# A change to a kernel

A Trainium2 kernel in Tile. Each change is traced through the code before it is run; then its result is given, and at the end why.

## The inputs

From the reference program:

~~~python
D_MODEL = 1024
BATCH = 1
SEQ = 512
DEPTH = 2
GRID_W = 64
CTX_LEN = 256
HEAD_DIM = 64
N_HEADS = D_MODEL // HEAD_DIM
HEADS_A = N_HEADS // 2
HEADS_B = N_HEADS - HEADS_A
GQA_GROUP = 4
KV_A = HEADS_A // GQA_GROUP
KV_B = HEADS_B // GQA_GROUP
WINDOW = 128
Q_BLOCK = 128
HEADS_C = D_MODEL // (2 * HEAD_DIM)
FFN_HIDDEN = ((8 * D_MODEL // 3 + 255) // 256) * 256
ROPE_THETA = 10000.0
EPS = 1e-6
NEG_INF = -1e30
N_EVEN = (DEPTH + 1) // 2
N_ODD = DEPTH // 2
EVEN_IN = (HEADS_A + 2 * KV_A + HEADS_B + 2 * KV_B) * HEAD_DIM
EVEN_OUT = (HEADS_A + HEADS_B) * HEAD_DIM
ODD_IN = 3 * 2 * HEADS_C * HEAD_DIM
ODD_OUT = HEADS_C * 2 * HEAD_DIM
kernel_name = "hybrid_dit_window_axial_diff_prefix"
_drawn_inputs = setup_inputs
def setup_inputs(seed: int = 0) -> dict:
    key = jax.random.key(seed)
    ks = jax.random.split(key, 26)
    f32 = jnp.float32
    def nrm(k, shape, s):
        return jax.random.normal(k, shape, f32) * s
    def gain(k, shape):
        return 1.0 + 0.02 * jax.random.normal(k, shape, f32)
    D, F, d = D_MODEL, FFN_HIDDEN, HEAD_DIM
    return {
        "x": nrm(ks[0], (BATCH, SEQ, D), 1.0),
        "c": nrm(ks[1], (BATCH, D), 1.0),
        "ctx": nrm(ks[2], (BATCH, CTX_LEN, D), 1.0),
        "c_ctx": nrm(ks[3], (D,), 1.0),
        "mod_w": nrm(ks[4], (DEPTH, D, 6 * D), 0.5 * D ** -0.5),
        "mod_b": nrm(ks[5], (DEPTH, 6 * D), 0.02),
        "norm_mix_w": gain(ks[6], (DEPTH, D)),
        "norm_ffn_w": gain(ks[7], (DEPTH, D)),
        "ev_w_in": nrm(ks[8], (N_EVEN, D, EVEN_IN), D ** -0.5),
        "ev_w_out": nrm(ks[9], (N_EVEN, EVEN_OUT, D), EVEN_OUT ** -0.5),
        "ev_qn_a": gain(ks[10], (N_EVEN, d)),
        "ev_kn_a": gain(ks[11], (N_EVEN, d)),
        "ev_qn_b": gain(ks[12], (N_EVEN, d)),
        "ev_kn_b": gain(ks[13], (N_EVEN, d)),
        "ev_sink_a": nrm(ks[14], (N_EVEN, HEADS_A), 0.5),
        "od_w_in": nrm(ks[15], (N_ODD, D, ODD_IN), D ** -0.5),
        "od_w_out": nrm(ks[16], (N_ODD, ODD_OUT, D), ODD_OUT ** -0.5),
        "od_qn": gain(ks[17], (N_ODD, d)),
        "od_kn": gain(ks[18], (N_ODD, d)),
        "od_lq1": nrm(ks[19], (N_ODD, d), 0.1),
        "od_lk1": nrm(ks[20], (N_ODD, d), 0.1),
        "od_lq2": nrm(ks[21], (N_ODD, d), 0.1),
        "od_lk2": nrm(ks[22], (N_ODD, d), 0.1),
        "od_subln": gain(ks[23], (N_ODD, 2 * d)),
        "ffn_w_in": nrm(ks[24], (DEPTH, D, 2 * F), D ** -0.5),
        "ffn_w_out": nrm(ks[25], (DEPTH, F, D), F ** -0.5),
    }
def setup_inputs(seed=0):
    import zlib
    import numpy as np
    out = dict(_drawn_inputs(seed))
    spreads = {}
    factors = {'norm_mix_w': 8.0,
     'norm_ffn_w': 6.625,
     'ev_qn_a': 8.0,
     'ev_kn_a': 8.0,
     'ev_qn_b': 8.0,
     'ev_kn_b': 8.0,
     'ev_sink_a': 8.0,
     'od_qn': 8.0,
     'od_kn': 8.0,
     'od_lq1': 8.0,
     'od_lk1': 8.0,
     'od_lq2': 37.516,
     'od_lk2': 8.0,
     'od_subln': 197.35}
    for name, (base, spread) in spreads.items():
        noise = np.random.default_rng([zlib.crc32(name.encode()), seed]).standard_normal(out[name].shape)
        drawn = base * np.exp(spread * noise) if base else spread * noise
        out[name] = __import__('jax').numpy.asarray(drawn.astype(out[name].dtype))
    for name, factor in factors.items():
        out[name] = (out[name] * factor).astype(out[name].dtype)
    return out
~~~

## The kernel

This version passes the check below.

~~~python
import math
from contextlib import ExitStack
import numpy as np
import concourse.bass as bass
import concourse.tile as tile
from concourse import mybir
from concourse._compat import with_exitstack
F32 = mybir.dt.float32
F32R = mybir.dt.float32r
BF16 = mybir.dt.bfloat16
AF = mybir.ActivationFunctionType
ALU = mybir.AluOpType
AX = mybir.AxisListType
AP = bass.AP
P = 128
D = 1024
KT = D // P
SEQ = 512
CTX = 256
NT = (SEQ + CTX) // P
NTX = SEQ // P
TOK = SEQ + CTX
HD = 64
FFN = 2816
NF = FFN // P
EPS = 1e-6
NEG = -1e30
GRID_W = 64
THETA = 10000.0
CTX_FIRST = (4, 5, 0, 1, 2, 3)
WB0, WB1 = 5, 5
MODS = (0, 1, 1, 2)
LAM_INIT = 0.8 - 0.6 * math.exp(-0.3)
C_ID, C_S2, C_MK, C_ONE = 0, 128, 130, 386
C_N = C_ONE + 128
def swap_pairs(ap):
    dims = [list(d) for d in ap.ap]
    step, n = dims[-1]
    return AP(ap.tensor, ap.offset + step, dims[:-1] + [[2 * step, n // 2], [-step, 2]])
def bc(ap, pos, n):
    dims = [list(d) for d in ap.ap]
    return AP(ap.tensor, ap.offset, dims[:pos] + [[0, n]] + dims[pos:])
def dram_rows(ap, n=P):
    return AP(ap.tensor, ap.offset, [[0, n]] + [list(d) for d in ap.ap])
@with_exitstack
def backbone(es: ExitStack, tc: tile.TileContext, x, c, ctx, c_ctx, mod_w, mod_b, norm_mix_w, norm_ffn_w,
             ev_w_in, ev_w_out, ev_qn_a, ev_kn_a, ev_qn_b, ev_kn_b, ev_sink_a,
             od_w_in, od_w_out, od_qn, od_kn, od_lq1, od_lk1, od_lq2, od_lk2, od_subln,
             ffn_w_in, ffn_w_out, consts, rope, out):
    nc = tc.nc
    PSUM = bass.MemoryType.PSUM
    cp = es.enter_context(tc.tile_pool(name="cp", bufs=1))
    keep = es.enter_context(tc.tile_pool(name="keep", bufs=1))
    small = es.enter_context(tc.tile_pool(name="small", bufs=6))
    p_sc = es.enter_context(tc.tile_pool(name="p_sc", bufs=2, space=PSUM))
    p_1 = es.enter_context(tc.tile_pool(name="p_1", bufs=1, space=PSUM))
    turn = {"acc": 0, "tr": 0}
    def phase_pool(name, side="left"):
        return tc.tile_pool(name=name, bufs=1, side=side, reuse_waits="tile")
    class Pool:
        def __init__(self, name, side="left"):
            self.cm = phase_pool(name, side)
            self.pool = self.cm.__enter__()
        def close(self):
            self.cm.__exit__(None, None, None)
    def raw_tile(shape, name):
        return keep.tile(shape, F32, name=name, tag="raw", bufs=2)
    def acc_tile(name, n=512, one=None):
        if one is None:
            one = turn["acc"] = 1 - turn["acc"]
        return p_1.tile([P, 512], F32, name=name, tag=f"acc{one}")[:, :n]
    def tr_tile(name, shape, dt=F32, one=None):
        if one is None:
            one = turn["tr"] = 1 - turn["tr"]
        return p_1.tile(shape, dt, name=name, tag=f"tr{one}")
    def f32(ap):
        return ap.bitcast(F32)
    cst = cp.tile([P, C_N], F32, name="cst")
    nc.sync.dma_start(cst, consts)
    rows = cp.tile([48, P], F32, name="rows")
    nc.scalar.dma_start(rows[0:8, :], c.rearrange("o (k p) -> (o k) p", p=P))
    nc.scalar.dma_start(rows[8:16, :], c_ctx.rearrange("(k p) -> k p", p=P))
    nc.scalar.dma_start(rows[16:32, :], norm_mix_w.rearrange("l (k p) -> (l k) p", p=P))
    nc.scalar.dma_start(rows[32:48, :], norm_ffn_w.rearrange("l (k p) -> (l k) p", p=P))
    brows = cp.tile([96, P], F32, name="brows")
    nc.scalar.dma_start(brows, mod_b.rearrange("l (k p) -> (l k) p", p=P))
    ident = cst[:, C_ID:C_ID + P]
    identr = cp.tile([P, P], F32R, name="identr")
    nc.scalar.copy(identr, ident)
    identb = cp.tile([P, P], BF16, name="identb")
    nc.scalar.copy(identb, ident)
    maskb = cp.tile([P, 2, P], BF16, name="maskb")
    nc.scalar.copy(maskb.rearrange("p a b -> p (a b)"), cst[:, C_MK:C_MK + 2 * P])
    neghalf = cp.tile([P, 8], F32, name="neghalf")
    nc.gpsimd.memset(neghalf, -0.5)
    nc.scalar.activation(rows[0:16, :], rows[0:16, :], AF.Silu)
    pcol = tr_tile("pcol", [P, 48])
    nc.tensor.transpose(pcol, rows, ident[0:48, 0:48])
    cols = cp.tile([P, 48], F32, name="cols")
    nc.vector.tensor_copy(cols, pcol)
    pb = tr_tile("pb", [P, 96])
    nc.tensor.transpose(pb, brows, ident[0:96, 0:96])
    bcol = cp.tile([P, 2, 6, KT], F32, name="bcol")
    nc.vector.tensor_copy(bcol.rearrange("p l j k -> p (l j k)"), pb)
    s_pad = cp.tile([P, KT, 32], F32, name="s_pad")
    nc.gpsimd.memset(s_pad, 0.0)
    nc.vector.tensor_copy(s_pad[:, :, 0:2], cols[:, 0:16].rearrange("p (i k) -> p k i", i=2))
    sel2 = cst[:, C_S2:C_S2 + 2]
    def rsqrt(ss, n, inv, tag):
        r = small.tile([P, n], F32, name="rs_" + tag, tag="rs_" + tag)
        nc.gpsimd.tensor_scalar(r, ss, inv, EPS, ALU.mult, ALU.add)
        nc.gpsimd.tensor_tensor(r, r, neghalf[:, :n], ALU.pow)
        return r
    modc = [cp.tile([P, 6, KT, 2], F32, name=f"modc{l}") for l in range(2)]
    aff = [cp.tile([P, 2, KT, 2], F32, name=f"aff{l}") for l in range(2)]
    def mod_chunk(l, part, n, width, pieces, new_tile, pool, bank, wide=None):
        c0 = part * D + n * width
        ps = p_1.tile([P, width], F32, name="mod", tag=bank) if wide is None else \
            wide.tile([P, 1024], F32, name="mod", tag="sc")[:, :width]
        kp = KT // pieces
        for pc in range(pieces):
            w = new_tile([P, kp, width], "modw")
            nc.sync.dma_start(
                w, mod_w[l, pc * kp * P:(pc + 1) * kp * P, c0:c0 + width].rearrange("(j p) n -> p j n", p=P))
            for a in range(kp):
                k = pc * kp + a
                j = k % 4
                nc.tensor.matmul(ps[32 * j:32 * j + 32, :], s_pad[:, k, :], w[:, a, :],
                                 start=k < 4, stop=k >= 4, tile_position=(0, 32 * j))
        r = pool.tile([P, width], F32, name="modr", tag="modr", bufs=2)
        nc.scalar.copy(r, ps)
        nb = width // P
        k0, k1 = n * nb, (n + 1) * nb
        pc2 = p_1.tile([P, nb, 2], F32, name="modcol", tag=bank)
        for b in range(nb):
            nc.tensor.matmul(pc2[:, b, :], r[:, b * P:(b + 1) * P], sel2, start=True, stop=True)
        nc.vector.tensor_tensor(modc[l][:, part, k0:k1, :], pc2, bc(bcol[:, l, part, k0:k1], 2, 2), ALU.add)
        if part in (1, 4):
            f = 0 if part == 1 else 1
            w0 = 16 + 16 * f + 8 * l
            nc.vector.scalar_tensor_tensor(aff[l][:, f, k0:k1], modc[l][:, part, k0:k1], 1.0,
                                           bc(cols[:, w0 + k0:w0 + k1], 2, 2), ALU.add, ALU.mult)
    def gate_rows(l, part, pool, n):
        res = []
        for i in range(n):
            g = pool.tile([P, D], F32, name=f"g{i}", tag=f"g{i}")
            for h in range(2):
                ps = acc_tile("gps")
                for k in range(4):
                    col = modc[l][:, part, 4 * h + k, i:i + 1]
                    nc.tensor.matmul(ps[:, k * P:(k + 1) * P], col.to_broadcast([P, P]), ident,
                                     start=True, stop=True)
                nc.scalar.copy(g[:, h * 512:(h + 1) * 512], ps)
            res.append(g)
        return res
    hT = [keep.tile([P, KT, TOK], F32R, name="hThi", tag="hThi"),
          keep.tile([P, KT, TOK], F32R, name="hTlo", tag="hTlo")]
    def norm_hT(t, xt, l, f, pool):
        i = 0 if t < NTX else 1
        h = pool.tile([P, D], F32, name="nh", tag="nh", bufs=1)
        ss = small.tile([P, 1], F32, name="nss", tag="nss")
        nc.scalar.activation(h, xt, AF.Square, accum_out=ss)
        r = rsqrt(ss, 1, 1.0 / D, "n")
        nc.scalar.activation(h, xt, AF.Copy, scale=r)
        hc = pool.tile([P, KT, P], F32, name="nhc", tag="nhc", bufs=1)
        for g in range(2):
            pt = tr_tile("npt", [P, 4, P], one=1)
            for k in range(4):
                nc.tensor.transpose(pt[:, k, :], h[:, (4 * g + k) * P:(4 * g + k + 1) * P], ident)
            for k in range(4):
                kk = 4 * g + k
                nc.vector.tensor_scalar(hc[:, kk, :], pt[:, k, :], aff[l][:, f, kk, i:i + 1],
                                        modc[l][:, 3 * f, kk, i:i + 1], ALU.mult, ALU.add)
        hi = hT[0][:, :, t * P:(t + 1) * P]
        nc.scalar.copy(hi, hc)
        nc.vector.tensor_sub(hT[1][:, :, t * P:(t + 1) * P], hc, f32(hi))
    def unit(pool, views, shape, bufs, name, sub=None):
        raw = raw_tile(shape, name + "r")
        for dst, src in views(raw):
            nc.sync.dma_start(dst, src)
        hi = pool.tile(shape, F32R, name=name + "h", tag="whi", bufs=bufs)
        lo = pool.tile(shape, F32R, name=name + "l", tag="wlo", bufs=bufs)
        nc.scalar.copy(hi, raw)
        (sub or nc.vector).tensor_sub(lo, raw, f32(hi))
        return hi, lo
    def load_x(t):
        xt = keep.tile([P, D], F32, name=f"x{t}", tag="xo", bufs=6)
        src = x[0, t * P:(t + 1) * P, :] if t < NTX else ctx[0, (t - NTX) * P:(t - NTX + 1) * P, :]
        nc.sync.dma_start(xt, src)
        return xt
    def rope_raw(pool):
        rp = pool.tile([P, NTX, 2, HD], F32, name="rp", tag="rp")
        nc.sync.dma_start(rp, rope)
        return rp
    def rope_tables(pool, rp, wq, wk):
        w = pool.tile([P, 2, HD], F32, name="rw", tag="rw")
        nc.sync.dma_start(w[:, 0, :], dram_rows(wq))
        nc.sync.dma_start(w[:, 1, :], dram_rows(wk))
        nc.vector.tensor_scalar(w[:, 0, :], w[:, 0, :], HD ** -0.5, None, ALU.mult)
        tb = pool.tile([P, 2, NTX, 2, HD], F32, name="rt", tag="rt")
        for j in range(2):
            nc.vector.tensor_tensor(tb[:, j, :, 0, :], rp[:, :, 0, :], bc(w[:, j, :], 1, NTX), ALU.mult)
            sw = swap_pairs(w[:, j, :])
            nc.vector.tensor_tensor(tb[:, j, :, 1, :].rearrange("p t (a b) -> p t a b", b=2),
                                    rp[:, :, 1, :].rearrange("p t (a b) -> p t a b", b=2),
                                    bc(sw, 1, NTX), ALU.mult)
        return w, tb
    def qk_norm_rope(ps, nq, nk, t, w, tb, pool):
        n = nq + nk
        sq = pool.tile([P, n * HD], F32, name="sq", tag="qz", bufs=2)
        nc.scalar.activation(sq, ps[:, :n * HD], AF.Square)
        ss = small.tile([P, n], F32, name="qss", tag="qss")
        nc.vector.tensor_reduce(ss, sq.rearrange("p (h d) -> p h d", d=HD), AX.X, ALU.add)
        r = rsqrt(ss, n, 1.0 / HD, "q")
        y = pool.tile([P, n, HD], F32, name="qy", tag="qy", bufs=2)
        nc.vector.tensor_tensor(y, ps[:, :n * HD].rearrange("p (h d) -> p h d", d=HD), bc(r, 2, HD), ALU.mult)
        parts = [(0, 0, nq), (1, nq, nk)]
        parts = [p for p in parts if p[2]]
        if t >= NTX:
            for j, h0, m in parts:
                nc.vector.tensor_tensor(y[:, h0:h0 + m], y[:, h0:h0 + m], bc(w[:, j, :], 1, m), ALU.mult)
            return y
        z = pool.tile([P, n, HD], F32, name="qz", tag="qz", bufs=2)
        for j, h0, m in parts:
            sn = tb[:, j, t, 1, :].rearrange("p (a b) -> p a b", b=2)
            ys = y[:, h0:h0 + m].rearrange("p h d -> p (h d)")
            for hh in range(1):
                nc.vector.tensor_tensor(
                    z[:, h0:h0 + m].rearrange("p h (a b) -> p h a b", b=2),
                    swap_pairs(y[:, h0:h0 + m]), bc(sn, 1, m), ALU.mult)
            nc.vector.tensor_tensor(y[:, h0:h0 + m], y[:, h0:h0 + m], bc(tb[:, j, t, 0, :], 1, m), ALU.mult)
        nc.vector.tensor_add(y, y, z)
        return y
    def project(ps, t, ws, c0, c1):
        hs = [hT[j][:, :, t * P:(t + 1) * P] for j in range(2)]
        for k in range(KT):
            whi, wlo = ws[k // 2]
            a, b = whi[:, k % 2, c0:c1], wlo[:, k % 2, c0:c1]
            nc.tensor.matmul(ps, hs[0][:, k, :], a, start=k == 0, stop=False)
            nc.tensor.matmul(ps, hs[0][:, k, :], b, start=False, stop=False)
            nc.tensor.matmul(ps, hs[1][:, k, :], a, start=False, stop=k == KT - 1)
    def residual(xt, ps, g, n, pool):
        tmp = pool.tile([P, 512], F32, name="rtmp", tag="rtmp", bufs=2)
        nc.vector.tensor_mul(tmp, ps, g[:, n * 512:(n + 1) * 512])
        nc.vector.tensor_add(xt[:, n * 512:(n + 1) * 512], xt[:, n * 512:(n + 1) * 512], tmp)
    def split(pool, src, shape, tag, bufs):
        hi = pool.tile(shape, F32R, name=tag + "h", tag=tag + "h", bufs=bufs)
        lo = pool.tile(shape, F32R, name=tag + "l", tag=tag + "l", bufs=bufs)
        nc.scalar.copy(hi, src)
        nc.vector.tensor_sub(lo, src, f32(hi))
        return hi, lo
    def transposed_probs(Pt, heads, tiles, pool):
        res = []
        per = 4 // heads
        for g0 in range(0, len(tiles), per):
            grp = tiles[g0:g0 + per]
            m = len(grp)
            pt = tr_tile("ppt", [P, per, heads, P], one=1)
            for a, kc in enumerate(grp):
                for hh in range(heads):
                    nc.tensor.transpose(pt[:, a, hh, :], Pt[:, hh, kc * P:(kc + 1) * P], ident)
            hi, lo = split(pool, pt[:, :m], [P, m, heads, P], "PT", 2)
            for a in range(m):
                res.append((hi[:, a], lo[:, a]))
        return res
    def in_proj0(b, tabs, wp, st, qp):
        qc, kc, vc = ((b * 256, 512 + 64 * b, 640 + 64 * b) if b < 2 else
                      (768 + (b - 2) * 256, 1280 + 64 * (b - 2), 1408 + 64 * (b - 2)))
        if b % 2 == 0:
            tabs[b // 2] = rope_tables(wp, tabs["rp"], *((ev_qn_a[0], ev_kn_a[0]) if b < 2 else (ev_qn_b[0], ev_kn_b[0])))
        w, tb = tabs[b // 2]
        ws = []
        for u in range(4):
            def views(raw, u=u):
                for c0, c1, s in ((0, 256, qc), (256, 320, kc), (320, 384, vc)):
                    yield raw[:, :, c0:c1], ev_w_in[0, u * 256:(u + 1) * 256, s:s + c1 - c0].rearrange(
                        "(j p) n -> p j n", p=P)
            ws.append(unit(wp, views, [P, 2, 384], WB0, "wi", nc.gpsimd if b else nc.vector))
        kT = st.tile([P, 2, TOK], F32R, name="kT", tag="kT", bufs=2)
        vv = st.tile([P, NT, 2, HD], F32R, name="vv", tag="vv", bufs=2)
        qs = {}
        yield qs, kT, vv
        for t in CTX_FIRST:
            ps = acc_tile("inps", 384, one=0)
            project(ps, t, ws, 0, 384)
            raw = wp.tile([P, 384], F32, name="qkv", tag="qkv", bufs=2)
            nc.scalar.copy(raw, ps)
            nc.scalar.copy(vv[:, t, 0, :], raw[:, 320:384])
            nc.gpsimd.tensor_sub(vv[:, t, 1, :], raw[:, 320:384], f32(vv[:, t, 0, :]))
            y = qk_norm_rope(raw, 4, 1, t, w, tb, wp)
            qd = wp.tile([P, 4, 2, HD], F32R, name="qd", tag="qd")
            nc.scalar.copy(qd[:, :, 0, :], y[:, 0:4])
            nc.vector.tensor_sub(qd[:, :, 1, :], y[:, 0:4], f32(qd[:, :, 0, :]))
            kd = wp.tile([P, 2, 2, HD], F32R, name="kd", tag="kd")
            kb = bc(y[:, 4, :], 1, 2)
            nc.scalar.copy(kd[:, 0], kb)
            nc.gpsimd.tensor_sub(kd[:, 1], kb, f32(kd[:, 0]))
            pt = tr_tile("qpt", [P, 4, P], F32R, one=0)
            for h in range(4):
                nc.tensor.transpose(pt[:, h, :], qd[:, h].rearrange("p a d -> p (a d)"), identr)
            qt = qp.tile([P, 4, P], F32R, name="qt", tag="qt", bufs=4 if qp is wp else 6)
            nc.scalar.copy(qt, f32(pt))
            qs[t] = qt
            pk = tr_tile("kpt", [P, 2, P], F32R, one=0)
            for j in range(2):
                nc.tensor.transpose(pk[:, j, :], kd[:, j].rearrange("p a d -> p (a d)"), identr)
            nc.scalar.copy(kT[:, :, t * P:(t + 1) * P], f32(pk))
            yield
    def attend0(b, t, state, o_t, sink, negsink, mp):
        qs, kT, vv = state
        isA = b < 2
        if t >= NTX:
            xt0, nx = 0, 0
        elif isA:
            xt0 = max(t - 1, 0)
            nx = min(t + 2, NTX) - xt0
        else:
            xt0, nx = 0, NTX
        n = CTX + nx * P
        vt = [4, 5] + list(range(xt0, xt0 + nx))
        for hp in range(2):
            Pt = mp.tile([P, 2, TOK], F32, name="Pt", tag="Pt", bufs=2)
            mx = small.tile([P, 2], F32, name="mx", tag="mx")
            nm = small.tile([P, 2], F32, name="nm", tag="nm")
            sm = small.tile([P, 2], F32, name="sm", tag="sm")
            hs = 4 * b + 2 * hp
            for hh in range(2):
                sc = p_sc.tile([P, 1024], F32, name="sc", tag="sc")
                q = qs[t][:, 2 * hp + hh, :]
                nc.tensor.matmul(sc[:, 256:512], q, kT[:, 0, SEQ:TOK], start=True, stop=False)
                nc.tensor.matmul(sc[:, 256:512], q, kT[:, 1, SEQ:TOK], start=False, stop=True)
                if nx:
                    k0, k1 = xt0 * P, (xt0 + nx) * P
                    masks = []
                    if isA and t > 0:
                        masks.append((t - 1 - xt0, 0))
                    if isA and t < NTX - 1:
                        masks.append((t + 1 - xt0, 1))
                    so = sc[:, 512:512 + nx * P]
                    nc.tensor.matmul(so, q, kT[:, 0, k0:k1], start=True, stop=False)
                    nc.tensor.matmul(so, q, kT[:, 1, k0:k1], start=False, stop=not masks)
                    for a, (kk, mk) in enumerate(masks):
                        nc.tensor.matmul(so[:, kk * P:(kk + 1) * P], identb, maskb[:, mk, :],
                                         start=False, stop=a == len(masks) - 1)
                s = sc[:, 256:256 + n]
                c1 = slice(hh, hh + 1)
                if isA:
                    nc.vector.tensor_reduce(mx[:, c1], s, AX.X, ALU.max)
                    nc.vector.scalar_tensor_tensor(nm[:, c1], mx[:, c1], -1.0, negsink[:, hs + hh:hs + hh + 1],
                                                   ALU.mult, ALU.min)
                else:
                    nc.vector.tensor_reduce(nm[:, c1], s, AX.X, ALU.max, negate=True)
                nc.scalar.activation(Pt[:, hh, :n], s, AF.Exp, bias=nm[:, c1], accum_out=sm[:, c1])
            if isA:
                es_ = small.tile([P, 2], F32, name="es", tag="es")
                nc.gpsimd.tensor_add(es_, nm, sink[:, hs:hs + 2])
                nc.scalar.activation(es_, es_, AF.Exp)
            if isA:
                nc.vector.tensor_add(sm, sm, es_)
            rc = small.tile([P, 2], F32, name="rc", tag="rc")
            nc.vector.reciprocal(rc, sm)
            nc.scalar.activation(Pt[:, 0, :n], Pt[:, 0, :n], AF.Copy, scale=rc[:, 0:1])
            nc.gpsimd.tensor_scalar(Pt[:, 1, :n], Pt[:, 1, :n], rc[:, 1:2], None, ALU.mult)
            PT = transposed_probs(Pt, 2, list(range(n // P)), mp)
            av = acc_tile("av", 256, one=1)
            for a, (hi, lo) in enumerate(PT):
                v = vv[:, vt[a]].rearrange("p a d -> p (a d)")
                nc.tensor.matmul(av, v, hi.rearrange("p h q -> p (h q)"), start=a == 0, stop=False)
                nc.tensor.matmul(av, v, lo.rearrange("p h q -> p (h q)"), start=False, stop=a == len(PT) - 1)
            kt = 2 * b + hp
            tmp = mp.tile([P, P], F32, name="otmp", tag="otmp", bufs=2)
            nc.scalar.copy(tmp[0:64, :], av[64:128, 0:P])
            nc.scalar.copy(tmp[64:128, :], av[0:64, P:2 * P])
            nc.vector.tensor_add(o_t[t][0:64, kt, :], av[0:64, 0:P], tmp[0:64, :])
            nc.vector.tensor_add(o_t[t][64:128, kt, :], av[64:128, P:2 * P], tmp[64:128, :])
    def neg_lambda(mp):
        lqk = mp.tile([HD, 4], F32, name="lqk")
        for j, a in enumerate((od_lq1, od_lk1, od_lq2, od_lk2)):
            nc.sync.dma_start(lqk[:, j:j + 1], a.rearrange("o d -> d o"))
        lpr = mp.tile([HD, 2], F32, name="lpr")
        l3 = lqk.rearrange("p (a b) -> p a b", b=2)
        nc.vector.tensor_tensor(lpr, l3[:, :, 0], l3[:, :, 1], ALU.mult)
        lps = acc_tile("lps", 2, one=1)
        nc.tensor.matmul(lps, cst[0:HD, C_ONE:C_ONE + P], lpr, start=True, stop=True)
        lex = mp.tile([P, 2], F32, name="lex")
        nc.scalar.activation(lex, lps, AF.Exp)
        nlam = mp.tile([P, 1], F32, name="nlam")
        nc.vector.tensor_tensor(nlam, lex[:, 1:2], lex[:, 0:1], ALU.subtract)
        nc.vector.tensor_scalar(nlam, nlam, -LAM_INIT, None, ALU.add)
        return nlam
    def in_proj1(h, tabs, wp, st):
        w, tb = tabs
        ws = []
        for u in range(4):
            def views(raw, u=u):
                for j in range(3):
                    yield raw[:, :, j * P:(j + 1) * P], od_w_in[
                        0, u * 256:(u + 1) * 256, j * D + h * P:j * D + (h + 1) * P].rearrange(
                        "(j p) n -> p j n", p=P)
            ws.append(unit(wp, views, [P, 2, 384], WB1, "wi", nc.gpsimd if h else nc.vector))
        kT = st.tile([P, 2, TOK], F32R, name="kT", tag="kT")
        vv = st.tile([P, NT, 2, P], F32R, name="vv", tag="vv")
        qs = {}
        yield qs, kT, vv
        for t in CTX_FIRST:
            nq = 2 if t < NTX else 0
            n = 384 if nq else 256
            ps = acc_tile("inps", n, one=0)
            project(ps, t, ws, 384 - n, 384)
            raw = wp.tile([P, 384], F32, name="qkv", tag="qkv", bufs=2)
            nc.scalar.copy(raw[:, :n], ps)
            v = raw[:, n - P:n]
            nc.scalar.copy(vv[:, t, 0, :], v)
            nc.gpsimd.tensor_sub(vv[:, t, 1, :], v, f32(vv[:, t, 0, :]))
            y = qk_norm_rope(raw, nq, 2, t, w, tb, wp)
            if nq:
                qd = wp.tile([P, 2, 2, 2, HD], F32R, name="qd", tag="qd")
                yb = bc(y[:, 0:2], 2, 2)
                nc.scalar.copy(qd[:, 0], yb)
                nc.vector.tensor_sub(qd[:, 1], yb, f32(qd[:, 0]))
                pt = tr_tile("qpt", [P, 2, 2, P], F32R, one=0)
                for j in range(2):
                    for a in range(2):
                        nc.tensor.transpose(pt[:, j, a, :], qd[:, j, a].rearrange("p a d -> p (a d)"), identr)
                qt = st.tile([P, 2, 2, P], F32R, name="qt", tag="qt", bufs=4)
                nc.scalar.copy(qt, f32(pt))
                qs[t] = qt
            kd = wp.tile([P, 2, 2, HD], F32R, name="kd", tag="kd")
            nc.scalar.copy(kd[:, :, 0, :], y[:, nq:nq + 2])
            nc.gpsimd.tensor_sub(kd[:, :, 1, :], y[:, nq:nq + 2], f32(kd[:, :, 0, :]))
            pk = tr_tile("kpt", [P, 2, P], F32R, one=0)
            for a in range(2):
                nc.tensor.transpose(pk[:, a, :], kd[:, a].rearrange("p a d -> p (a d)"), identr)
            nc.scalar.copy(kT[:, :, t * P:(t + 1) * P], f32(pk))
            yield
    def attend1(h, t, state, o_t, nlam, subln, mp):
        qs, kT, vv = state
        mx = small.tile([P, 2], F32, name="mx", tag="mx")
        sm = small.tile([P, 2], F32, name="sm", tag="sm")
        E = []
        for a in range(2):
            sc = p_sc.tile([P, 1024], F32, name="sc", tag="sc")
            for s0, k0, k1 in ((256, SEQ, TOK), (512, 0, SEQ)):
                so = sc[:, s0:s0 + k1 - k0]
                nc.tensor.matmul(so, qs[t][:, 0, a, :], kT[:, a, k0:k1], start=True, stop=False)
                nc.tensor.matmul(so, qs[t][:, 1, a, :], kT[:, a, k0:k1], start=False, stop=True)
            s = sc[:, 256:256 + TOK]
            nc.vector.tensor_reduce(mx[:, a:a + 1], s, AX.X, ALU.max, negate=True)
            e = mp.tile([P, 1, TOK], F32, name="e", tag="e", bufs=4)
            nc.scalar.activation(e[:, 0], s, AF.Exp, bias=mx[:, a:a + 1], accum_out=sm[:, a:a + 1])
            E.append(e)
        rc = small.tile([P, 2], F32, name="rc", tag="rc")
        nc.vector.reciprocal(rc, sm)
        rt = small.tile([P, 1], F32, name="rt", tag="rt")
        nc.vector.scalar_tensor_tensor(rt, sm[:, 0:1], nlam, rc[:, 1:2], ALU.mult, ALU.mult)
        nc.vector.scalar_tensor_tensor(E[0][:, 0], E[1][:, 0], rt, E[0][:, 0], ALU.mult, ALU.add)
        PT = transposed_probs(E[0], 1, list(range(NT)), mp)
        av = acc_tile("av", 256, one=1)
        vt = [4, 5, 0, 1, 2, 3]
        for a, (hi, lo) in enumerate(PT):
            v = vv[:, vt[a]].rearrange("p a d -> p (a d)")
            nc.tensor.matmul(av, hi[:, 0], v, start=a == 0, stop=False)
            nc.tensor.matmul(av, lo[:, 0], v, start=False, stop=a == len(PT) - 1)
        o1 = mp.tile([P, P], F32, name="o1", tag="o1", bufs=2)
        nc.scalar.activation(o1, av[:, P:2 * P], AF.Copy, scale=rc[:, 0:1])
        oc = o_t[t][:, h * P:(h + 1) * P]
        nc.vector.scalar_tensor_tensor(oc, av[:, 0:P], rc[:, 0:1], o1, ALU.mult, ALU.add)
        ss = small.tile([P, 1], F32, name="oss", tag="oss")
        nc.scalar.activation(o1, oc, AF.Square, accum_out=ss)
        r = rsqrt(ss, 1, 1.0 / P, "o")
        nc.vector.scalar_tensor_tensor(oc, oc, r, subln, ALU.mult, ALU.mult)
    def out_units(wp, w_out):
        ws = []
        for k in range(KT):
            def views(raw, k=k):
                yield raw, w_out[0, k * P:(k + 1) * P, :]
            ws.append(unit(wp, views, [P, D], 8, "wo"))
        return ws
    def out_proj(l, ws, o_t, xs, ntok, op):
        g = gate_rows(l, 2, op, 2 if ntok > NTX else 1)
        def operand(t):
            if xs[t] is None:
                xs[t] = load_x(t)
            if l == 0:
                return split(op, o_t[t], [P, KT, P], "os", 2)
            ohi = op.tile([P, KT, P], F32R, name="osh", tag="osh", bufs=2)
            olo = op.tile([P, KT, P], F32R, name="osl", tag="osl", bufs=2)
            for q in range(2):
                pt = tr_tile("opt", [P, 4, P], one=0)
                for k in range(4):
                    kk = 4 * q + k
                    nc.tensor.transpose(pt[:, k, :], o_t[t][:, kk * P:(kk + 1) * P], ident)
                nc.scalar.copy(ohi[:, 4 * q:4 * q + 4], pt)
                nc.vector.tensor_sub(olo[:, 4 * q:4 * q + 4], pt, f32(ohi[:, 4 * q:4 * q + 4]))
            return ohi, olo
        nxt = operand(0)
        for t in range(ntok):
            ohi, olo = nxt
            if t + 1 < ntok:
                nxt = operand(t + 1)
            for n in range(2):
                ps = acc_tile("ops")
                for k in range(KT):
                    a, b = (z[:, n * 512:(n + 1) * 512] for z in ws[k])
                    nc.tensor.matmul(ps, ohi[:, k, :], a, start=k == 0, stop=False)
                    nc.tensor.matmul(ps, ohi[:, k, :], b, start=False, stop=False)
                    nc.tensor.matmul(ps, olo[:, k, :], a, start=False, stop=k == KT - 1)
                residual(xs[t], ps, g[0 if t < NTX else 1], n, op)
            norm_hT(t, xs[t], l, 1, op)
    def ffn(l, xs, ntok, wp, fp, done, mods=()):
        n_tok = ntok * P
        segs = [(0, SEQ)] + ([(SEQ, TOK)] if ntok > NTX else [])
        first_segs = segs if ntok > NTX else [(0, SEQ // 2), (SEQ // 2, SEQ)]
        g = None
        for p in range(NF // 2):
            def w_in(c0, name):
                res = []
                for u in range(2):
                    def views(raw, u=u):
                        yield raw, ffn_w_in[l, u * 512:(u + 1) * 512, c0:c0 + 256].rearrange(
                            "(j p) n -> p j n", p=P)
                    res.append(unit(wp, views, [P, 4, 256], 8, name))
                return res
            wg, wu = w_in(p * 256, "wg"), w_in(FFN + p * 256, "wu")
            wo = []
            for j in range(2):
                def views(raw, j=j):
                    yield raw, ffn_w_out[l, (2 * p + j) * P:(2 * p + j + 1) * P, :]
                wo.append(unit(wp, views, [P, D], 8, "wd"))
            hid = []
            for j in range(2):
                def half(w, ps, sgs):
                    for sg in sgs:
                        for k in range(KT):
                            whi, wlo = (z[:, k % 4, j * P:(j + 1) * P] for z in w[k // 4])
                            for a, b, q in ((whi, 0, 0), (whi, 1, 1), (wlo, 0, 2)):
                                for s0, s1 in sg:
                                    nc.tensor.matmul(ps[:, s0:s1], a, hT[b][:, k, s0:s1],
                                                     start=k == 0 and q == 0, stop=k == KT - 1 and q == 2)
                pg, pu = (p_sc.tile([P, 1024], F32, name=name, tag="sc") for name in ("pg", "pu"))
                if p == 0 and j == 0:
                    for s in first_segs:
                        half(wg, pg, [[s]])
                        half(wu, pu, [[s]])
                else:
                    half(wg, pg, [segs])
                    half(wu, pu, [segs])
                pg, pu = pg[:, :n_tok], pu[:, :n_tok]
                sg = fp.tile([P, n_tok], F32, name="sg", tag="sg", bufs=1)
                nc.scalar.activation(sg, pg, AF.Silu)
                nc.vector.tensor_mul(sg, sg, pu)
                hid.append(split(fp, sg, [P, n_tok], "hd", 4))
            if g is None:
                g = gate_rows(l, 5, fp, 2 if ntok > NTX else 1)
            for t in CTX_FIRST[:ntok] if ntok > NTX else range(ntok):
                for n in range(2):
                    ps = acc_tile("dps")
                    for j in range(2):
                        hh, hl = (z[:, t * P:(t + 1) * P] for z in hid[j])
                        a, b = (z[:, n * 512:(n + 1) * 512] for z in wo[j])
                        nc.tensor.matmul(ps, hh, a, start=j == 0, stop=False)
                        nc.tensor.matmul(ps, hh, b, start=False, stop=False)
                        nc.tensor.matmul(ps, hl, a, start=False, stop=j == 1)
                    residual(xs[t], ps, g[0 if t < NTX else 1], n, fp)
                if p == NF // 2 - 1:
                    done(t, fp)
            for i, mod in enumerate(mods[3 * p:3 * p + 3]):
                mod_chunk(*mod, 256, 2, lambda shape, name: fp.tile(shape, F32, name=name, tag="mw"), fp, f"tr{i % 2}")
    start = Pool("start")
    def start_mod(n):
        for part in range(2):
            new = [raw_tile if n == 3 and part == 0 else
                   (lambda shape, name: start.pool.tile(shape, F32, name=name, tag="mw", bufs=6))]
            mod_chunk(0, part, n, 256, 2, new[0], start.pool, f"acc{part}", p_sc)
    xs = {t: load_x(t) for t in CTX_FIRST[:2]}
    start_mod(0)
    start_mod(1)
    xs.update({t: load_x(t) for t in CTX_FIRST[2:]})
    xT = start.pool.tile([P, KT, TOK], F32, name="xT")
    for t in CTX_FIRST:
        h = start.pool.tile([P, D], F32, name="nh", tag="nh")
        ss = small.tile([P, 1], F32, name="nss", tag="nss")
        nc.scalar.activation(h, xs[t], AF.Square, accum_out=ss)
        nc.vector.tensor_scalar(h, xs[t], rsqrt(ss, 1, 1.0 / D, "n"), None, ALU.mult)
        for g in range(2):
            pt = tr_tile("npt", [P, 4, P])
            for k in range(4):
                nc.tensor.transpose(pt[:, k, :], h[:, (4 * g + k) * P:(4 * g + k + 1) * P], ident)
            nc.scalar.copy(xT[:, 4 * g:4 * g + 4, t * P:(t + 1) * P], pt)
    start_mod(2)
    start_mod(3)
    for k in range(KT):
        for i, (s0, s1) in ((1, (SEQ, TOK)), (0, (0, SEQ))):
            nc.vector.tensor_scalar(xT[:, k, s0:s1], xT[:, k, s0:s1], aff[0][:, 0, k, i:i + 1],
                                    modc[0][:, 0, k, i:i + 1], ALU.mult, ALU.add)
        nc.scalar.copy(hT[0][:, k, :], xT[:, k, :])
        nc.vector.tensor_sub(hT[1][:, k, :], xT[:, k, :], f32(hT[0][:, k, :]))
    mods = [(0, part, n) for part in (2, 3, 4, 5) for n in range(4)]
    wp = Pool("mw0", "right")
    tabs = {"rp": rope_raw(wp.pool)}
    def new_mw(shape, name):
        return wp.pool.tile(shape, F32, name=name, tag="mw", bufs=2)
    start.close()
    at = Pool("mix0")
    sink = at.pool.tile([P, 8], F32, name="sink")
    nc.sync.dma_start(sink, dram_rows(ev_sink_a[0]))
    negsink = at.pool.tile([P, 8], F32, name="negsink")
    nc.vector.tensor_scalar(negsink, sink, -1.0, None, ALU.mult)
    proj = in_proj0(0, tabs, wp.pool, at.pool, wp.pool)
    state = next(proj)
    for _ in proj:
        pass
    o_t = [keep.tile([P, KT, P], F32, name=f"o{t}", tag="xo", bufs=6) for t in range(NT)]
    for b in range(4):
        proj = in_proj0(b + 1, tabs, wp.pool, at.pool, (wp if b % 2 else at).pool) if b < 3 else None
        nxt = next(proj) if proj else None
        if b == 3:
            wp.close()
            wp = Pool("w0", "right")
            ws = out_units(wp.pool, ev_w_out)
        for t in CTX_FIRST if proj else range(NT):
            attend0(b, t, state, o_t, sink, negsink, at.pool)
            if proj:
                next(proj)
            for _ in range(MODS[b] if t % 2 or not proj else 0):
                if mods:
                    mod_chunk(*mods.pop(0), 256, 2, new_mw if proj else raw_tile, at.pool, "tr0")
        state = nxt
    at.close()
    op = Pool("op0")
    xs = [None] * NT
    out_proj(0, ws, o_t, xs, NT, op.pool)
    op.close()
    fp = Pool("ffn0")
    ffn(0, xs, NT, wp.pool, fp.pool, lambda t, pool: norm_hT(t, xs[t], 1, 0, pool),
        [(1, part, n) for part in range(6) for n in range(4)])
    wp.close()
    wp = Pool("mw1", "right")
    tabs = rope_tables(wp.pool, rope_raw(wp.pool), od_qn[0], od_kn[0])
    fp.close()
    more = Pool("more")
    at = Pool("mix1")
    subln = at.pool.tile([P, P], F32, name="subln")
    nc.sync.dma_start(subln, dram_rows(od_subln[0]))
    nc.vector.tensor_scalar(subln, subln, 1.0 - LAM_INIT, None, ALU.mult)
    nlam = neg_lambda(at.pool)
    odd = Pool("odd")
    even = Pool("even")
    proj = in_proj1(0, tabs, wp.pool, even.pool)
    state = next(proj)
    for _ in proj:
        pass
    o_t = [keep.tile([P, D], F32, name=f"o{t}", tag="xo", bufs=6) if t < 2 else
           more.pool.tile([P, D], F32, name=f"o{t}", tag="mo", bufs=2) for t in range(NTX)]
    for h in range(8):
        proj = in_proj1(h + 1, tabs, wp.pool, (even if h % 2 else odd).pool) if h < 7 else None
        nxt = next(proj) if proj else None
        if h == 7:
            wp.close()
            even.close()
            wp = Pool("w1", "right")
            ws = out_units(wp.pool, od_w_out)
        for t in range(NTX):
            attend1(h, t, state, o_t, nlam, subln, at.pool)
            if proj:
                for _ in range((2, 2, 1, 1)[t]):
                    next(proj)
        state = nxt
    odd.close()
    at.close()
    op = Pool("op1")
    out_proj(1, ws, o_t, xs, NTX, op.pool)
    op.close()
    more.close()
    fp = Pool("ffn1")
    ffn(1, xs, NTX, wp.pool, fp.pool,
        lambda t, pool: nc.sync.dma_start(out[0, t * P:(t + 1) * P, :], xs[t]))
    fp.close()
    wp.close()
def _constants():
    k = np.zeros((P, C_N), np.float32)
    p = np.arange(P)
    k[:, C_ID:C_ID + P] = np.eye(P)
    k[:, C_S2] = p % 32 == 0
    k[:, C_S2 + 1] = p % 32 == 1
    k[:, C_MK:C_MK + P] = np.where(p[None, :] >= p[:, None], 0.0, NEG)
    k[:, C_MK + P:C_MK + 2 * P] = np.where(p[None, :] <= p[:, None], 0.0, NEG)
    k[:, C_ONE:C_ONE + P] = 1.0
    t = np.arange(SEQ)
    nf = HD // 4
    inv = np.float32(THETA) ** (-np.arange(nf, dtype=np.float32) / np.float32(nf))
    ang = np.concatenate([(t // GRID_W).astype(np.float32)[:, None] * inv,
                          (t % GRID_W).astype(np.float32)[:, None] * inv], axis=-1).astype(np.float32)
    cos, sin = np.cos(ang), np.sin(ang)
    r = np.empty((SEQ, 2, HD), np.float32)
    r[:, 0] = np.repeat(cos, 2, axis=-1)
    r[:, 1, 0::2] = -sin
    r[:, 1, 1::2] = sin
    r = np.ascontiguousarray(r.reshape(NTX, P, 2, HD).transpose(1, 0, 2, 3))
    return {"consts": k, "rope": r}
_INS = ["x", "c", "ctx", "c_ctx", "mod_w", "mod_b", "norm_mix_w", "norm_ffn_w",
        "ev_w_in", "ev_w_out", "ev_qn_a", "ev_kn_a", "ev_qn_b", "ev_kn_b", "ev_sink_a",
        "od_w_in", "od_w_out", "od_qn", "od_kn", "od_lq1", "od_lk1", "od_lq2", "od_lk2", "od_subln",
        "ffn_w_in", "ffn_w_out", "consts", "rope"]
_OUTS = [((1, SEQ, D), "float32")]
def kernel(**inputs):
    import concourse.bacc as _bacc
    import concourse.tile as _tile
    from concourse import mybir as _mybir
    from concourse.bass_utils import run_bass_kernel_spmd as _run
    nc = _bacc.Bacc("TRN2", target_bir_lowering=False, num_devices=1)
    inputs = {**inputs, **_constants()}
    arrays, args = {}, []
    for name in _INS:
        a = np.ascontiguousarray(inputs[name])
        arrays[f"in_{name}_dram"] = a
        args.append(nc.dram_tensor(f"in_{name}_dram", a.shape, _mybir.dt.from_np(a.dtype), kind="ExternalInput").ap())
    for i, (shape, dtype) in enumerate(_OUTS):
        dt = _mybir.dt.from_np(np.dtype(dtype))
        args.append(nc.dram_tensor(f"out_{i}_dram", shape, dt, kind="ExternalOutput").ap())
    with _tile.TileContext(nc, schedule_with_timeline_sim=True) as tc:
        backbone(tc, *args)
    r = _run(nc, [arrays], core_ids=[0])
    got = tuple(r.results[0][f"out_{i}_dram"] for i in range(len(_OUTS)))
    return got[0]
~~~

## The check

Each version is built for the chip and then run in the instruction-level simulator with its race detector on. The run must end, and the outputs must be finite and agree with the reference within bounds. A version can fail by a data race, a semaphore race, a deadlock, NaN or inf, wrong values, a read of memory that it has not written, or a refusal by the build. The simulator fills memory that was never written with NaN and refuses most reads of bytes that still belong to an earlier tile. Tile gives a tile its slot at its first write; tiles of one tag take their slots in the order in which the code first writes them, while other ready work may be reordered; a deadlock over slots is found when the kernel is built.

## Change 1, to the kernel above

~~~diff
--- before.py
+++ after.py
@@ -29,7 +29,7 @@
 THETA = 10000.0
 CTX_FIRST = (4, 5, 0, 1, 2, 3)
 WB0, WB1 = 5, 5
-MODS = (0, 1, 1, 2)
+MODS = (0, 0, 0, 2)
 LAM_INIT = 0.8 - 0.6 * math.exp(-0.3)
 C_ID, C_S2, C_MK, C_ONE = 0, 128, 130, 386
 C_N = C_ONE + 128
@@ -188,11 +188,9 @@
         src = x[0, t * P:(t + 1) * P, :] if t < NTX else ctx[0, (t - NTX) * P:(t - NTX + 1) * P, :]
         nc.sync.dma_start(xt, src)
         return xt
-    def rope_raw(pool):
-        rp = pool.tile([P, NTX, 2, HD], F32, name="rp", tag="rp")
+    def rope_tables(pool, wq, wk):
+        rp = raw_tile([P, NTX, 2, HD], "rp")
         nc.sync.dma_start(rp, rope)
-        return rp
-    def rope_tables(pool, rp, wq, wk):
         w = pool.tile([P, 2, HD], F32, name="rw", tag="rw")
         nc.sync.dma_start(w[:, 0, :], dram_rows(wq))
         nc.sync.dma_start(w[:, 1, :], dram_rows(wk))
@@ -255,7 +253,7 @@
         for g0 in range(0, len(tiles), per):
             grp = tiles[g0:g0 + per]
             m = len(grp)
-            pt = tr_tile("ppt", [P, per, heads, P], one=1)
+            pt = tr_tile("ppt", [P, per, heads, P])
             for a, kc in enumerate(grp):
                 for hh in range(heads):
                     nc.tensor.transpose(pt[:, a, hh, :], Pt[:, hh, kc * P:(kc + 1) * P], ident)
@@ -267,7 +265,7 @@
         qc, kc, vc = ((b * 256, 512 + 64 * b, 640 + 64 * b) if b < 2 else
                       (768 + (b - 2) * 256, 1280 + 64 * (b - 2), 1408 + 64 * (b - 2)))
         if b % 2 == 0:
-            tabs[b // 2] = rope_tables(wp, tabs["rp"], *((ev_qn_a[0], ev_kn_a[0]) if b < 2 else (ev_qn_b[0], ev_kn_b[0])))
+            tabs[b // 2] = rope_tables(wp, *((ev_qn_a[0], ev_kn_a[0]) if b < 2 else (ev_qn_b[0], ev_kn_b[0])))
         w, tb = tabs[b // 2]
         ws = []
         for u in range(4):
@@ -279,6 +277,7 @@
         kT = st.tile([P, 2, TOK], F32R, name="kT", tag="kT", bufs=2)
         vv = st.tile([P, NT, 2, HD], F32R, name="vv", tag="vv", bufs=2)
         qs = {}
+        late = None
         yield qs, kT, vv
         for t in CTX_FIRST:
             ps = acc_tile("inps", 384, one=0)
@@ -288,23 +287,28 @@
             nc.scalar.copy(vv[:, t, 0, :], raw[:, 320:384])
             nc.gpsimd.tensor_sub(vv[:, t, 1, :], raw[:, 320:384], f32(vv[:, t, 0, :]))
             y = qk_norm_rope(raw, 4, 1, t, w, tb, wp)
-            qd = wp.tile([P, 4, 2, HD], F32R, name="qd", tag="qd")
+            qd = wp.tile([P, 4, 2, HD], F32R, name="qd", tag="qd", bufs=2)
             nc.scalar.copy(qd[:, :, 0, :], y[:, 0:4])
             nc.vector.tensor_sub(qd[:, :, 1, :], y[:, 0:4], f32(qd[:, :, 0, :]))
-            kd = wp.tile([P, 2, 2, HD], F32R, name="kd", tag="kd")
+            kd = wp.tile([P, 2, 2, HD], F32R, name="kd", tag="kd", bufs=2)
             kb = bc(y[:, 4, :], 1, 2)
             nc.scalar.copy(kd[:, 0], kb)
             nc.gpsimd.tensor_sub(kd[:, 1], kb, f32(kd[:, 0]))
-            pt = tr_tile("qpt", [P, 4, P], F32R, one=0)
-            for h in range(4):
-                nc.tensor.transpose(pt[:, h, :], qd[:, h].rearrange("p a d -> p (a d)"), identr)
-            qt = qp.tile([P, 4, P], F32R, name="qt", tag="qt", bufs=4 if qp is wp else 6)
-            nc.scalar.copy(qt, f32(pt))
-            qs[t] = qt
-            pk = tr_tile("kpt", [P, 2, P], F32R, one=0)
-            for j in range(2):
-                nc.tensor.transpose(pk[:, j, :], kd[:, j].rearrange("p a d -> p (a d)"), identr)
-            nc.scalar.copy(kT[:, :, t * P:(t + 1) * P], f32(pk))
+            if late:
+                late()
+            def late(t=t, qd=qd, kd=kd):
+                pt = p_1.tile([P, 4, P], F32R, name="qpt", tag="acc0")
+                for h in range(4):
+                    nc.tensor.transpose(pt[:, h, :], qd[:, h].rearrange("p a d -> p (a d)"), identr)
+                qt = qp.tile([P, 4, P], F32R, name="qt", tag="qt", bufs=4 if qp is wp else 6)
+                nc.scalar.copy(qt, f32(pt))
+                qs[t] = qt
+                pk = p_1.tile([P, 2, P], F32R, name="kpt", tag="acc0")
+                for j in range(2):
+                    nc.tensor.transpose(pk[:, j, :], kd[:, j].rearrange("p a d -> p (a d)"), identr)
+                nc.scalar.copy(kT[:, :, t * P:(t + 1) * P], f32(pk))
+            if t == CTX_FIRST[-1]:
+                late()
             yield
     def attend0(b, t, state, o_t, sink, negsink, mp):
         qs, kT, vv = state
@@ -320,7 +324,6 @@
         vt = [4, 5] + list(range(xt0, xt0 + nx))
         for hp in range(2):
             Pt = mp.tile([P, 2, TOK], F32, name="Pt", tag="Pt", bufs=2)
-            mx = small.tile([P, 2], F32, name="mx", tag="mx")
             nm = small.tile([P, 2], F32, name="nm", tag="nm")
             sm = small.tile([P, 2], F32, name="sm", tag="sm")
             hs = 4 * b + 2 * hp
@@ -345,8 +348,9 @@
                 s = sc[:, 256:256 + n]
                 c1 = slice(hh, hh + 1)
                 if isA:
-                    nc.vector.tensor_reduce(mx[:, c1], s, AX.X, ALU.max)
-                    nc.vector.scalar_tensor_tensor(nm[:, c1], mx[:, c1], -1.0, negsink[:, hs + hh:hs + hh + 1],
+                    mx = small.tile([P, 1], F32, name="mx", tag="mx")
+                    nc.vector.tensor_reduce(mx, s, AX.X, ALU.max)
+                    nc.vector.scalar_tensor_tensor(nm[:, c1], mx, -1.0, negsink[:, hs + hh:hs + hh + 1],
                                                    ALU.mult, ALU.min)
                 else:
                     nc.vector.tensor_reduce(nm[:, c1], s, AX.X, ALU.max, negate=True)
@@ -360,7 +364,7 @@
             rc = small.tile([P, 2], F32, name="rc", tag="rc")
             nc.vector.reciprocal(rc, sm)
             nc.scalar.activation(Pt[:, 0, :n], Pt[:, 0, :n], AF.Copy, scale=rc[:, 0:1])
-            nc.gpsimd.tensor_scalar(Pt[:, 1, :n], Pt[:, 1, :n], rc[:, 1:2], None, ALU.mult)
+            nc.vector.tensor_scalar(Pt[:, 1, :n], Pt[:, 1, :n], rc[:, 1:2], None, ALU.mult)
             PT = transposed_probs(Pt, 2, list(range(n // P)), mp)
             av = acc_tile("av", 256, one=1)
             for a, (hi, lo) in enumerate(PT):
@@ -401,6 +405,7 @@
         kT = st.tile([P, 2, TOK], F32R, name="kT", tag="kT")
         vv = st.tile([P, NT, 2, P], F32R, name="vv", tag="vv")
         qs = {}
+        late = None
         yield qs, kT, vv
         for t in CTX_FIRST:
             nq = 2 if t < NTX else 0
@@ -414,24 +419,30 @@
             nc.gpsimd.tensor_sub(vv[:, t, 1, :], v, f32(vv[:, t, 0, :]))
             y = qk_norm_rope(raw, nq, 2, t, w, tb, wp)
             if nq:
-                qd = wp.tile([P, 2, 2, 2, HD], F32R, name="qd", tag="qd")
+                qd = wp.tile([P, 2, 2, 2, HD], F32R, name="qd", tag="qd", bufs=2)
                 yb = bc(y[:, 0:2], 2, 2)
                 nc.scalar.copy(qd[:, 0], yb)
                 nc.vector.tensor_sub(qd[:, 1], yb, f32(qd[:, 0]))
-                pt = tr_tile("qpt", [P, 2, 2, P], F32R, one=0)
-                for j in range(2):
-                    for a in range(2):
-                        nc.tensor.transpose(pt[:, j, a, :], qd[:, j, a].rearrange("p a d -> p (a d)"), identr)
-                qt = st.tile([P, 2, 2, P], F32R, name="qt", tag="qt", bufs=4)
-                nc.scalar.copy(qt, f32(pt))
-                qs[t] = qt
-            kd = wp.tile([P, 2, 2, HD], F32R, name="kd", tag="kd")
+            kd = wp.tile([P, 2, 2, HD], F32R, name="kd", tag="kd", bufs=2)
             nc.scalar.copy(kd[:, :, 0, :], y[:, nq:nq + 2])
             nc.gpsimd.tensor_sub(kd[:, :, 1, :], y[:, nq:nq + 2], f32(kd[:, :, 0, :]))
-            pk = tr_tile("kpt", [P, 2, P], F32R, one=0)
-            for a in range(2):
-                nc.tensor.transpose(pk[:, a, :], kd[:, a].rearrange("p a d -> p (a d)"), identr)
-            nc.scalar.copy(kT[:, :, t * P:(t + 1) * P], f32(pk))
+            if late:
+                late()
+            def late(t=t, nq=nq, qd=qd if nq else None, kd=kd):
+                if nq:
+                    pt = p_1.tile([P, 2, 2, P], F32R, name="qpt", tag="acc0")
+                    for j in range(2):
+                        for a in range(2):
+                            nc.tensor.transpose(pt[:, j, a, :], qd[:, j, a].rearrange("p a d -> p (a d)"), identr)
+                    qt = st.tile([P, 2, 2, P], F32R, name="qt", tag="qt", bufs=4)
+                    nc.scalar.copy(qt, f32(pt))
+                    qs[t] = qt
+                pk = p_1.tile([P, 2, P], F32R, name="kpt", tag="acc0")
+                for a in range(2):
+                    nc.tensor.transpose(pk[:, a, :], kd[:, a].rearrange("p a d -> p (a d)"), identr)
+                nc.scalar.copy(kT[:, :, t * P:(t + 1) * P], f32(pk))
+            if t == CTX_FIRST[-1]:
+                late()
             yield
     def attend1(h, t, state, o_t, nlam, subln, mp):
         qs, kT, vv = state
@@ -595,11 +606,9 @@
                                     modc[0][:, 0, k, i:i + 1], ALU.mult, ALU.add)
         nc.scalar.copy(hT[0][:, k, :], xT[:, k, :])
         nc.vector.tensor_sub(hT[1][:, k, :], xT[:, k, :], f32(hT[0][:, k, :]))
-    mods = [(0, part, n) for part in (2, 3, 4, 5) for n in range(4)]
+    mods = [(0, part, n) for part in (2, 3, 4) for n in range(4)]
     wp = Pool("mw0", "right")
-    tabs = {"rp": rope_raw(wp.pool)}
-    def new_mw(shape, name):
-        return wp.pool.tile(shape, F32, name=name, tag="mw", bufs=2)
+    tabs = {}
     start.close()
     at = Pool("mix0")
     sink = at.pool.tile([P, 8], F32, name="sink")
@@ -624,7 +633,7 @@
                 next(proj)
             for _ in range(MODS[b] if t % 2 or not proj else 0):
                 if mods:
-                    mod_chunk(*mods.pop(0), 256, 2, new_mw if proj else raw_tile, at.pool, "tr0")
+                    mod_chunk(*mods.pop(0), 256, 2, raw_tile, at.pool, "acc0")
         state = nxt
     at.close()
     op = Pool("op0")
@@ -633,10 +642,10 @@
     op.close()
     fp = Pool("ffn0")
     ffn(0, xs, NT, wp.pool, fp.pool, lambda t, pool: norm_hT(t, xs[t], 1, 0, pool),
-        [(1, part, n) for part in range(6) for n in range(4)])
+        [(0, 5, n) for n in range(4)] + [(1, part, n) for part in range(6) for n in range(4)])
     wp.close()
     wp = Pool("mw1", "right")
-    tabs = rope_tables(wp.pool, rope_raw(wp.pool), od_qn[0], od_kn[0])
+    tabs = rope_tables(wp.pool, od_qn[0], od_kn[0])
     fp.close()
     more = Pool("more")
     at = Pool("mix1")
~~~

### Trace

1. The diff, in its order.
- `MODS` goes from (0,1,1,2) to (0,0,0,2): which blocks issue `mod_chunk`.
- `rope_raw` folds into `rope_tables`: `rp` [P,4,2,64] moves to tag `raw` (2 slots).
- `ppt` alternates `tr0`/`tr1` instead of staying on `tr1`.
- `in_proj0`: `qd`, `kd` get 2 buffers; the transposes move into a deferred `late()`, on PSUM tag `acc0` instead of `tr0`.
- `attend0`: `mx` becomes [P,1] per head; the second scaling of `Pt` moves from GpSimd to VectorE.
- `in_proj1`: the same `late()` form.
- `mods` keeps parts 2, 3, 4 (12 chunks); `tabs = {}`; `new_mw` is gone; `mod_chunk` in the mix phase uses `raw_tile` and `acc0`.
- `ffn(0, ...)` gets `[(0, 5, n) for n in range(4)]` in front of the 24 layer-1 chunks.
- Layer 1 calls `rope_tables(wp.pool, od_qn[0], od_kn[0])`.

2. Number of chunks issued in the mix phase. For b = 0, 1, 2 the range is `MODS[b]` = 0 or 0, so none. At b = 3 `proj` is None, so each of the 6 trips takes 2: 12 in all. The list has 3 parts × 4 = 12. The count is exact, and `modc[0]` parts 2, 3, 4 are written before `out_proj(0, ...)`. Its `gate_rows(l, 2, ...)` and `norm_hT(t, xs[t], l, 1, op)` (parts 3 and 4) have their data.

3. `rp` in `raw`: 512 floats = 2 KiB, under the slot's 1024 floats = 4 KiB. The DMA `nc.sync.dma_start(rp, rope)` writes it before `tb` reads it. For b = 2, `tb` (one buffer) waits for the projections of b = 1, whose units took their raw slots earlier in code order. Nothing in b = 1 waits on a later raw tile, so there is no cycle.

4. `late()` in `in_proj0`, by hand. Trip t=4: `late` is None, `qd`(4) and `kd`(4) are written, then `late` is bound. Trip t=5: `qd`(5) goes into the second slot and `late()` for 4 runs. Trip t=0: `qd`(0) needs the slot of `qd`(4), whose reader, `late(4)`, is already in the code. On the last trip, t=3, `late(2)` runs, then `if t == CTX_FIRST[-1]: late()`. All six tiles are produced before the last yield. Default arguments bind `t`, `qd`, `kd`, so no closure takes a later tile.

5. Can `acc0` deadlock? Block 0 has `qt` with 4 slots in `wp` and six tiles: 4, 5, 0, 1, then 2 must wait. `qpt`(2) then holds `acc0` until `qt`(2) is copied, which needs the release of `qs[4]` by `attend0(0, 4)`. That call has `nx = 0`, so it reads only `kT[:, :, SEQ:TOK]`, written by `late(4)` and `late(5)`, and `vv` of tiles 4 and 5. Its PSUM is `sc`, `tr0`/`tr1` and `av` on `one=1`, which is `acc1`. None is `acc0`, and no projection holds `tr0` or `tr1` any more. So it can finish and free the slot.

6. The same question at b = 2, also on 4 slots: `qpt`(2) holds `acc0` until `attend0(2, 4)`. Between them come `attend0(1, ...)` calls, which use no `acc0`; `mod_chunk` on `acc0` comes only at b = 3. The ring is open there too. Block 1 and block 3 use 6 slots.

7. `in_proj1`: `qd` exists only where `nq` is nonzero, and `qd if nq else None` does not evaluate the unbound name at t = 4. `qt` has 4 slots for 4 tiles. `kT` and `vv` alternate between `even` and `odd`.

8. VectorE on `Pt[:, 1, :n]` with scalar `rc[:, 1:2]` is SBUF to SBUF, legal and dependency-tracked. `mx` [P,1] is fully written by the reduce before it is read. PSUM: four single-bank tags and two `sc` slots of 4 KiB (two banks each) make 8 banks, as many as the PSUM has.

9. Now the FFN list. There are 4 + 24 = 28 chunks, taken as `mods[3 * p:3 * p + 3]` for p = 0..10, so up to 33; p = 9 takes the last one. Nothing is dropped. But who writes `modc[0][:, 5]`, and when? In trip p = 0 the code runs `hid`, then `if g is None: g = gate_rows(l, 5, fp, 2 ...)`, then the residual loop over `t`, and only at the end `for i, mod in enumerate(...)`. The chunks (0,5,0), (0,5,1), (0,5,2) are issued there, and (0,5,3) at the end of p = 1.

10. Is there another writer of part 5? `start_mod` does parts 0 and 1; the mix list now ends at part 4. `modc` tiles are declared once in `cp` with no memset; `mod_chunk`'s `nc.vector.tensor_tensor(modc[l][:, part, k0:k1, :], ...)` is their only writer. So `gate_rows` at p = 0 reads `modc[0][:, 5, 4 * h + k, i:i + 1]` as `col.to_broadcast([P, P])`, for all eight k and both i, before any write in program order. Could scheduling put the writes first? The read precedes the write in the code, so the tracked dependency is write-after-read: the chunks must wait for the gate matmuls, not the other way round.

11. What those bytes hold: `cp` is the first pool opened and stays open throughout, so no earlier tile lived there. `modc[0]` has its slot from part 0, and the part-5 columns were never written. They hold the NaN fill. The matmul reads them, `g` becomes NaN, and `residual` would spread it into every `xs[t]`.

12. Weighing: slots, banks and the deferred transposes close (steps 4 to 7); the riskiest of them is `acc0` held across `attend0(0, 4)`, closed by `nx = 0` and `one=1`. The certain fault on every schedule is the read of part 5 of `modc[0]` in `gate_rows` at p = 0. The read of unwritten memory is met before any NaN it would produce, so the forecast is a read of memory never written, with NaN as the neighbouring description.

Verdict before the run: it reads memory that it has not written, or goes out of bounds (chance of passing: 2 in 100).

### Result

The version read memory that it had not written, or went out of bounds.

~~~text
RuntimeError: Attempt to read data for sbuf tensor modc0_99 (id: 16) accessed memory that's uninitialized
~~~

## Trying a fix

Steps 9 and 10 found this fault: `modc0_99` is the tile named `modc0`, and the unwritten bytes are part 5, read by `gate_rows(l, 5, ...)`. A repair must issue those four chunks before that call; doing so inside `ffn` keeps the move out of the mix phase.

~~~diff
--- before.py
+++ after.py
@@ -563,4 +563,6 @@
                 hid.append(split(fp, sg, [P, n_tok], "hd", 4))
             if g is None:
+                for i, mod in enumerate(mods[:4]):
+                    mod_chunk(*mod, 256, 2, lambda shape, name: fp.tile(shape, F32, name=name, tag="mw"), fp, f"tr{i % 2}")
                 g = gate_rows(l, 5, fp, 2 if ntok > NTX else 1)
             for t in CTX_FIRST[:ntok] if ntok > NTX else range(ntok):
@@ -576,5 +578,5 @@
                 if p == NF // 2 - 1:
                     done(t, fp)
-            for i, mod in enumerate(mods[3 * p:3 * p + 3]):
+            for i, mod in enumerate(mods[4 + 3 * p:7 + 3 * p]):
                 mod_chunk(*mod, 256, 2, lambda shape, name: fp.tile(shape, F32, name=name, tag="mw"), fp, f"tr{i % 2}")
     start = Pool("start")
~~~

The first four list entries are part 5 of layer 0, so all its columns are written before the gate matmuls read them. The other 24 chunks go three per trip and end at p = 7; layer 1 passes an empty tuple. Tags and sizes stay as they were, and neither `mw` nor `tr0`/`tr1` is held by anything that waits for the gate. The remaining risk is a fault in layer 1, which comes after the failing read in the code. Chance of passing: 91 in 100.

The patched version passed the check.

The pass confirms that part 5 is written before `gate_rows` reads it, and shows no fault behind the first one; the patched version was not run on a chip. The patch cures the fault and keeps part 5 in the FFN. It gives up issuing those chunks after the p = 0 residuals: the gate, and so those residuals, wait for all four. The mix phase could take them instead, with part 5 back in `mods` and 3 as the last entry of `MODS`.

## Why change 1 failed

The code's order decides: Tile's tracked dependencies follow program order, so a write that stands after a read of the same bytes waits for it and cannot supply it.

In the first kernel, the mix phase protected the `gate_rows(l, 5, ...)` call: 3 + 3 + 12 = 18 places took all 16 chunks, part 5 included, before `ffn`.

A chip's result would be wrong too: layer 0's FFN gate would be built from leftover bytes.

The trace in hindsight. The forecast was right; steps 9 and 10 decided it and hold. Recounted: 4 + 24 = 28 chunks; in the failing version p = 0 takes indices 0 to 2, index 3 falls to p = 1, and p = 9 takes index 27, the last. The mix phase issues 6 × 2 = 12 of 12. PSUM comes to 4 + 2 × 2 = 8 banks.

Step 6 has one slip: with `late()`, `qpt`(2) of block 2 is issued on trip t=3, after `attend0(1, 3)`, so no `attend0(1, ...)` call stands between it and `attend0(2, 4)` in the code; its conclusion holds.

The doubts closed in steps 3 to 8 (`acc0` held by `qpt`, the deferred `late()`, `rp` in `raw`) stand in the patched version too, since its patch leaves those lines alone; its pass settles them for the check.

To carry over. When work that produces a table is moved into a later phase's interleaved list, find the first reader of each moved part in that phase and count, trip by trip, whether every chunk is issued before it in program order.
